# A change to a kernel

A Trainium2 kernel in raw Bass for eight cores. Each change is traced through the code before it is run; then its result is given, and at the end why.

## The inputs

From the reference program:

~~~python
D_MODEL = 2048
BATCH = 8
SEQ = 2048
DEPTH = 1
N_META = 16
POOL_WIDTH = D_MODEL // 2
POOL_WINDOWS = (2, 4, 8, 16)
N_POOL_GROUPS = len(POOL_WINDOWS)
POOL_GROUP_DIM = POOL_WIDTH // N_POOL_GROUPS
CONV_WIDTH = D_MODEL // 2
CONV_KERNEL = 31
D_FF = 4 * D_MODEL
IN_COLS = POOL_WIDTH + 2 * CONV_WIDTH + 2 * D_MODEL
RMS_EPS = 1e-6
LN_EPS = 1e-5
def setup_inputs(seed: int = 0) -> dict:
    key = jax.random.key(seed)
    ks = jax.random.split(key, 24)
    f32 = jnp.float32
    n = lambda k, shape, s: jax.random.normal(k, shape, f32) * s
    gain = lambda k, shape: 1.0 + 0.05 * jax.random.normal(k, shape, f32)
    return {
        "x": jax.random.normal(ks[0], (BATCH, SEQ, D_MODEL), f32),
        "meta": n(ks[1], (N_META, D_MODEL), 1.0),
        "g_pre_mix": gain(ks[2], (DEPTH, D_MODEL)),
        "w_in": n(ks[3], (DEPTH, D_MODEL, IN_COLS), D_MODEL ** -0.5),
        "w_pool_grp": n(ks[4], (DEPTH, N_POOL_GROUPS, POOL_GROUP_DIM, POOL_GROUP_DIM), POOL_GROUP_DIM ** -0.5),
        "pool_scale": gain(ks[5], (DEPTH, POOL_WIDTH)),
        "w_pool_out": n(ks[6], (DEPTH, POOL_WIDTH, D_MODEL), POOL_WIDTH ** -0.5),
        "w_dw": n(ks[7], (DEPTH, CONV_KERNEL, CONV_WIDTH), CONV_KERNEL ** -0.5),
        "b_dw": n(ks[8], (DEPTH, CONV_WIDTH), 0.02),
        "conv_ln_g": gain(ks[9], (DEPTH, CONV_WIDTH)),
        "conv_ln_b": n(ks[10], (DEPTH, CONV_WIDTH), 0.02),
        "w_conv_out": n(ks[11], (DEPTH, CONV_WIDTH, D_MODEL), CONV_WIDTH ** -0.5),
        "w_o": n(ks[12], (DEPTH, D_MODEL, D_MODEL), D_MODEL ** -0.5),
        "g_post_mix": gain(ks[13], (DEPTH, D_MODEL)),
        "g_pre_mlp": gain(ks[14], (DEPTH, D_MODEL)),
        "w_up": n(ks[15], (DEPTH, D_MODEL, D_FF), D_MODEL ** -0.5),
        "w_down": n(ks[16], (DEPTH, D_FF, D_MODEL), D_FF ** -0.5),
        "g_post_mlp": gain(ks[17], (DEPTH, D_MODEL)),
    }
~~~

## The kernel

This version passes the check below. Parts that the changes do not touch are left out, as marked.

~~~python
import contextlib
import numpy as np
import concourse.bass as bass
import concourse.mybir as mybir
from concourse.bass_utils import run_bass_kernel_spmd
F32 = mybir.dt.float32
BF16 = mybir.dt.bfloat16
AF = mybir.ActivationFunctionType
ALU = mybir.AluOpType
AX = mybir.AxisListType
D = 2048
SEQ = 2048
NMETA = 16
CW = 1024
KCONV = 31
TP = 1024
NPASS = SEQ // TP
RMS_EPS = 1e-6
# ... lines 19 to 30 left out
    def up(self, sem, *step):
        n = self.now.get(sem, 0) + 1
        self.now[sem] = n
        assert self.value.setdefault((sem,) + step, n) == n, (sem, step)
        return 1
    def at(self, sem, *step):
        if self.strict:
            return self.value[(sem,) + step]
        return self.value.get((sem,) + step, 1)
class Dry:
    def then_inc(self, sem, n):
        return self
    def wait_ge(self, sem, n):
        return self
    def step(self, *a, **k):
# ... lines 46 to 48 left out
def build_program():
    nc = bass.Bass("TRN2", target_bir_lowering=False, dynamic_dma_scratch_size=DMA_SCRATCH)
    def din(name, shape):
        return nc.dram_tensor(name, list(shape), F32, kind="ExternalInput").ap()
# ... lines 53 to 65 left out
    def sb(off, shape, dt, name):
        nbytes = int(np.prod(shape[1:])) * (2 if dt == BF16 else 4)
        cnt[0] += 1
        assert off + nbytes <= SB_END, (name, off, nbytes)
        return nc.alloc_sbuf_tensor_at(f"{name}_{cnt[0]}", list(shape), dt, offset=off).ap()
    ptr = [SB_BASE]
    def room(nbytes):
        at = ptr[0]
# ... lines 74 to 77 left out
    gpm, gpl, gqm, gql = (cst[:, 248 + 16 * i:264 + 16 * i] for i in range(4))
    psc, bdw, lng, lnb = (cst[:, 312 + 8 * i:320 + 8 * i] for i in range(4))
    ones_f = sb(room(512), [128, 128], F32, "ones")
    eps = sb(room(12), [128, 3], F32, "eps")
# ... lines 82 to 85 left out
    U0 = room(32768)
# ... lines 87 to 93 left out
    U = sb(U0, [128, 2, 16, 512], BF16, "u")
    F = sb(F0, [128, 2, 16, 512], F32, "f")
# ... lines 96 to 101 left out
    hsq = sb(H0, [128, 8, 512], F32, "hsq")
    vst = sb(H0 + 16384, [128, 2, TP], F32, "vst")
    sgst = sb(H0 + 24576, [128, 2, TP], F32, "sgst")
    aa = sb(A0, [128, 8, 1056], BF16, "aa")
    pA = sb(P0, [128, 8, TP], BF16, "pA")
    def piece(i, name):
# ... lines 108 to 114 stand in the diff
    e4 = [piece(i, f"e4{i}") for i in range(2)]
    hqs = [piece(2 + i, f"hqs{i}") for i in range(3)]
    NRS = 3
    rs = [piece(5 + i, f"rs{i}") for i in range(NRS)]
    x_r = [accY, accH]
    n_r = [r_o, piece(9, "rn1")]
    i_r = [r_o, piece(7, "ri1")]
# ... lines 122 to 126 left out
    uTm = sb(S0 + 1024, [128, 16, 16], BF16, "uTm")
    mss = sb(S0 + 1536, [128, 16], F32, "mss")
    mrt = sb(S0 + 1600, [128, 16], F32, "mrt")
    rowA = [cc[:, i, 0:512] for i in range(8)]
    rowB = [sb(H0 + 16384 + 2048 * i, [128, 512], F32, f"rowB{i}") for i in range(8)]
    rowX = [piece(2 + i, f"rowX{i}") for i in range(3)]
# ... lines 133 to 144 stand in the diff
        i = len(tiles)
        tile_no[name] = i
        tiles.append(src)
        slot_of.append(slot)
        slot_before.append(users[slot][-1] if users[slot] else None)
        users[slot].append(i)
        slot_use.append(len(users[slot]))
    after_conv, after_pool = {}, {}
    for s in range(NPASS):
        ahead = [((kind, s, t), w_in_d[IN_AT[kind] + t]) for kind, t in FRONT]
# ... lines 155 to 178 left out
    T = Counts()
    BK = {}
    with contextlib.ExitStack() as es:
        def semaphore(name):
            return es.enter_context(nc.semaphore("s_" + name))
        mm_done, act_done, dve_done = semaphore("mm_done"), semaphore("act_done"), semaphore("dve_done")
        tile_in = [semaphore(f"tile{i}") for i in range(8)]
        x0_in = [semaphore(f"x0_{i}") for i in range(8)]
        x1_in = [semaphore(f"x1_{i}") for i in range(4)]
# ... lines 188 to 196 left out
        def bank_of(*step):
            return banks[BK.get(step, 0)]
# ... lines 199 to 202 left out
        def tensor(e):
# ... lines 204 to 212 left out
            def next_bank(step, by):
                i = ring[0] % 6
                ring[0] += 1
                return take(i, step, by)
            def arrive(name):
                i = tile_no[name]
                e.wait_ge(tile_in[slot_of[i]], 16 * slot_use[i])
                return slots[slot_of[i]]
            def leave(name):
                T.value[("mm", "tile", tile_no[name])] = T.now["mm"]
            def group(step, by, w, n, c0, nk, rhs, pace=None, cols_n=512):
                bk = next_bank(step, by)
                for k in range(nk):
                    if pace is not None:
                        pace(k)
                    inst = e.matmul(bk[:, 0:cols_n], lhsT=w[:, k * n + c0:k * n + c0 + 128], rhs=rhs(k), start=(k == 0),
                                    stop=(k == nk - 1))
# ... lines 230 to 238 stand in the diff
                    for oc in range(2):
                        inst = e.matmul(bks[oc], lhsT=w[:, k * 256 + oc * 128:k * 256 + oc * 128 + 128], rhs=U[:, h, k, :],
                                        start=(k == 0), stop=(k == 15))
                        if k == 15:
                            inst.then_inc(mm_done, T.up("mm", *steps[oc]))
            def meta_group(kind, j, w, c0, i):
                step = ("m" + kind, j)
                bk = take(6 + i, step, "act")
                for k in range(16):
                    inst = e.matmul(bk[:, 0:16], lhsT=w[:, k * 256 + c0:k * 256 + c0 + 128], rhs=uTm[:, k, :],
                                    start=(k == 0), stop=(k == 15))
                inst.then_inc(mm_done, T.up("mm", *step))
            def ones_sum(step, acc, by, bk=6, n=512, c0=0):
                b = take(bk, step, by)
                e.matmul(b[:, c0:c0 + n], lhsT=ones_f, rhs=acc, start=True, stop=True).then_inc(
                    mm_done, T.up("mm", *step))
# ... lines 255 to 259 left out
                return lambda k: e.wait_ge(dve_done, T.at("dve", "u", s, h, k))
            def in_tile(kind, s, t, w, halves):
# ... lines 262 to 271 stand in the diff
                ones_sum(("lnq", s, h), acq, "dve", 7)
            for s in range(NPASS):
                if s == 0:
                    held = []
                    for kind, t in RAW:
# ... lines 277 to 304 stand in the diff
                        e.wait_ge(wgrp_in, 16)
                    for g in range(4):
                        e.wait_ge(dve_done, T.at("dve", "dsb", s, 2 * g + 1))
                        for h in range(2):
                            for dj in range(2):
                                bk = next_bank(("grp", s, 2 * g + dj, h), "act")
                                for kc in range(2):
                                    inst = e.matmul(bk, lhsT=wgrp[:, g, kc, dj * 128:(dj + 1) * 128],
# ... lines 313 to 322 stand in the diff
                    leave((kind, s, t))
# ... lines 324 to 335 stand in the diff
                        e.wait_ge(act_done, T.at("act", "grp", s, 7, 1))
                    for j in (2 * pr, 2 * pr + 1):
                        group(("ya", s, h, j), "dve", w, 512, (j % 4) * 128, 8, lambda k: pA[:, k, h * 512:(h + 1) * 512])
                    if pr % 2 == 1:
                        leave(("po", s, h, pr // 2))
                def convolved(h, pr):
                    w = arrive(("co", s, h, pr // 2))
                    for j in (2 * pr, 2 * pr + 1):
                        pace = None
                        if j == 0:
                            pace = lambda k: e.wait_ge(act_done, T.at("act", "pB", s, h, k))
                        group(("yb", s, h, j), "dve", w, 512, (j % 4) * 128, 8, lambda k: pB[h][k], pace)
                    if pr % 2 == 1:
# ... lines 349 to 373 stand in the diff
                    w = arrive(("up", s, q, t))
                    for oc in range(2):
                        for h in halves:
                            pace = None
                            if q == 0 and t == 0 and oc == 0:
                                pace = lambda k: e.wait_ge(act_done, T.at("act", "u2", s, h, k))
                            group(("up", s, q, 2 * t + oc, h), "act", w, 256, oc * 128, 16, lambda k: U[:, h, k, :], pace)
                            if q == 0 and t == 0 and oc == 0 and h == 0:
                                e.wait_ge(dve_done, T.at("dve", "ay", s, 1, 15))
# ... lines 383 to 385 left out
                def dn_tile(q, t, halves):
                    w = arrive(("dn", s, q, t))
                    for oc in range(2):
                        for h in halves:
                            pace = None
                            if t == 0 and oc == 0:
                                pace = lambda k: e.wait_ge(dve_done, T.at("dve", "hid", s, q, k, h))
# ... lines 393 to 414 left out
                for g, (h, c0, n) in enumerate(groups(s)):
                    for t in range(8):
                        w = arrive(("dn", s, 3, t))
                        for oc in range(2):
                            pace = None
                            if t == 0 and oc == 0 and c0 == 0:
                                pace = lambda k: e.wait_ge(dve_done, T.at("dve", "hid", s, 3, k, h))
# ... lines 422 to 432 left out
        def scalar(e):
            def root(step, dst, n=512, bias=eps[:, 0:1]):
                e.wait_ge(mm_done, T.at("mm", *step))
                e.activation(out=dst, in_=bank_of(*step)[:, 0:n], func=AF.Sqrt, scale=1.0 / D,
                             bias=bias).then_inc(act_done, T.up("act", *step))
            def x_square(h, k):
                n = h * 16 + k
                if k == 0:
                    dst = xsq0[h]
                else:
                    if n >= 8 and (n - 8) % 16:
                        e.wait_ge(dve_done, T.at("dve", "a0", (n - 8) // 16, (n - 8) % 16))
                    dst = hsq[:, n % 8, :]
                e.activation(out=dst, in_=F[:, h, k, :], func=AF.Square).then_inc(act_done, T.up("act", "q0", h, k))
            e.wait_ge(dve_done, T.at("dve", "consts"))
            e.wait_ge(cst_in, 16)
            for k in range(16):
                e.wait_ge(x0_in[k // 2], 16)
# ... lines 451 to 469 stand in the diff
                half = slice(h * 512, (h + 1) * 512)
                if kind == "v":
                    if j >= 2:
                        e.wait_ge(dve_done, T.at("dve", "glu", s, j - 2))
                    e.activation(out=vst[:, j % 2, half], in_=bk, func=AF.Copy).then_inc(
                        act_done, T.up("act", "v", s, j, h))
                elif kind == "g":
                    if j >= 2:
                        e.wait_ge(dve_done, T.at("dve", "glu", s, j - 2))
                    e.activation(out=sgst[:, j % 2, half], in_=bk, func=AF.Sigmoid).then_inc(
                        act_done, T.up("act", "g", s, j, h))
                elif kind == "z":
# ... lines 482 to 487 left out
                    e.activation(out=zx[j % 4][:, 15 + h * 512:527 + h * 512], in_=bk, func=AF.Copy).then_inc(
                        act_done, T.up("act", "z", s, j, h))
                else:
# ... lines 491 to 497 left out
                    e.activation(out=(gsa if kind == "ga" else gsb)[h][:, j, :], in_=bk, func=AF.Sigmoid).then_inc(
                        act_done, T.up("act", kind, s, j, h))
            def meta_evict(kind, j):
                e.wait_ge(mm_done, T.at("mm", "m" + kind, j))
                bk = bank_of("m" + kind, j)
                if kind == "v":
                    e.activation(out=vm[:, j, :], in_=bk[:, 0:16], func=AF.Copy).then_inc(act_done, T.up("act", "mv", j))
                elif kind == "g":
                    e.activation(out=sgm[:, j, :], in_=bk[:, 0:16], func=AF.Sigmoid).then_inc(
                        act_done, T.up("act", "mg", j))
# ... lines 508 to 513 stand in the diff
                    e.wait_ge(dve_done, T.at("dve", "lnscale", s, 0, 7))
                if j >= 3:
                    e.wait_ge(dve_done, T.at("dve", "acq", s, h, j - 2))
                e.activation(out=acq if j == 0 else csq[j % 2], in_=cc[:, j, h * 512:(h + 1) * 512],
                             func=AF.Square).then_inc(act_done, T.up("act", "csq", s, h, j))
            def ln_root(s, h):
                e.wait_ge(dve_done, T.at("dve", "lnq", s, h))
                e.activation(out=acq, in_=acq, func=AF.Sqrt, bias=eps[:, 1:2]).then_inc(act_done, T.up("act", "lnsd", s, h))
            def ln_silu(s, h, j):
                e.wait_ge(dve_done, T.at("dve", "lnscale", s, h, j))
                e.activation(out=pB[h][j], in_=cc[:, j, h * 512:(h + 1) * 512], func=AF.Silu, scale=lng[:, j:j + 1],
# ... lines 525 to 540 stand in the diff
                                 scale=wdw[:, j * KCONV:j * KCONV + 1], bias=bdw[:, j:j + 1]).then_inc(
                        act_done, T.up("act", "tap0", s, j))
                def group_evict():
                    for g in range(4):
                        for h in range(2):
                            e.wait_ge(mm_done, T.at("mm", "grp", s, 2 * g + 1, h))
                            for dj in range(2):
                                j = 2 * g + dj
# ... lines 549 to 570 stand in the diff
                    if s > 0 and (kind, t) == ("v", 0):
                        root(("NF", s - 1, 1), e4[1], bias=0.0)
                    if s > 0 and (kind, t) == ("z", 1):
                        first_tap(0)
                        first_tap(1)
# ... lines 576 to 594 stand in the diff
                    conv_square(s, 1, j)
                def y_evict(h, oc):
                    e.wait_ge(mm_done, T.at("mm", "y", s, h, oc))
                    if oc == 0:
                        e.wait_ge(dve_done, T.at("dve", "m", s, h, 15))
                    bk = bank_of("y", s, h, oc)
                    e.activation(out=F[:, h, oc, :], in_=bk, func=AF.Copy).then_inc(act_done, T.up("act", "yc", s, h, oc))
# ... lines 602 to 607 stand in the diff
                    if k == 0:
                        if h == 0:
                            e.wait_ge(mm_done, T.at("mm", "NO", s, 1))
                    elif n >= 3:
                        e.wait_ge(dve_done, T.at("dve", "hqn", s, n - 3))
                    e.activation(out=(accY, accH)[h] if k == 0 else hqs[n % 3], in_=F[:, h, k, :],
                                 func=AF.Square).then_inc(act_done, T.up("act", "hq", s, h, k))
                def relu(q, jj, h, n):
                    e.wait_ge(mm_done, T.at("mm", "up", s, q, jj, h))
                    if n >= NRS:
                        e.wait_ge(dve_done, T.at("dve", "rs", s, n - NRS))
# ... lines 619 to 638 stand in the diff
                n = 1
                for i in range(16):
# ... lines 641 to 657 left out
                for oc in range(16):
                    for h in range(2):
                        e.wait_ge(mm_done, T.at("mm", "dn", s, 0, oc, h))
                        e.activation(out=F[:, h, oc, :], in_=bank_of("dn", s, 0, oc, h), func=AF.Copy).then_inc(
                            act_done, T.up("act", "dn", s, 0, oc, h))
                for q in range(1, 4):
                    for jj in range(16):
# ... lines 665 to 667 left out
                        if q == 1 and jj == 1:
                            for h in range(2):
                                e.wait_ge(mm_done, T.at("mm", "NH", s, h))
                                e.activation(out=e4[h], in_=bank_of("NH", s, h), func=AF.Square,
                                             scale=4.0 * RMS_EPS ** 0.5 / D, bias=eps[:, 2:3]).then_inc(
# ... lines 673 to 685 left out
                for g, (h, c0, w) in enumerate(groups(s)):
                    for oc in range(16):
                        part = F[:, h, oc, c0:c0 + w]
                        e.wait_ge(dve_done, T.at("dve", "dn3", s, g, oc, "sum"))
                        e.activation(out=bank_of("dn3", s, g, oc)[:, 0:w], in_=part, func=AF.Square).then_inc(
                            act_done, T.up("act", "fq", s, g, oc))
                        if s == LAST:
                            e.activation(out=part, in_=part, func=AF.Copy, scale=gql[:, oc:oc + 1]).then_inc(
# ... lines 694 to 700 left out
        def vector(e):
            def add(out, a, b, *step):
                return e.tensor_tensor(out=out, in0=a, in1=b, op=ALU.add).then_inc(dve_done, T.up("dve", *step))
            def inverse(r, *step):
                e.wait_ge(act_done, T.at("act", *step))
                e.reciprocal(out=r, in_=r).then_inc(dve_done, T.up("dve", "inv", *step))
                e.wait_ge(dve_done, T.at("dve", "inv", *step))
            e.memset(ones_f, 1.0)
            e.memset(eps[:, 0:1], RMS_EPS)
            e.memset(eps[:, 1:2], LN_EPS)
# ... lines 711 to 717 stand in the diff
                acc = xsq0[h]
                e.wait_ge(act_done, T.at("act", "q0", h, k))
                if k > 1:
                    e.wait_ge(dve_done, T.at("dve", "a0", h, k - 1))
                add(acc, acc, hsq[:, (h * 16 + k) % 8, :], "a0", h, k)
# ... lines 723 to 728 stand in the diff
                half = slice(h * 512, (h + 1) * 512)
                for j in range(2):
                    e.wait_ge(mm_done, T.at("mm", kind, 0, j, h))
                    if kind == "z":
                        e.wait_ge(dve_done, T.at("dve", "u", 0, 0, 4))
                        out = zx[j][:, 15 + h * 512:527 + h * 512]
                    else:
# ... lines 736 to 774 stand in the diff
                                           op0=ALU.mult, op1=ALU.mult).then_inc(dve_done, T.up("dve", "fr", s, h, k))
                if k > 0:
# ... lines 777 to 780 left out
            def last_tail(g, i):
# ... lines 782 to 784 left out
                e.tensor_tensor(out=part, in0=part, in1=e4[h][:, c0:c0 + w].unsqueeze(1).broadcast_to([128, 4, w]),
                                op=ALU.mult).then_inc(dve_done, T.up("dve", "fr", LAST, g, i))
# ... lines 787 to 790 left out
            for s in range(NPASS):
# ... lines 792 to 795 left out
                def glu(j):
                    if s == 0:
                        e.wait_ge(act_done, T.at("act", "mv", j))
                        e.wait_ge(act_done, T.at("act", "mg", j))
                        e.tensor_tensor(out=halo_a[:, j, 14:30], in0=vm[:, j, :], in1=sgm[:, j, :], op=ALU.mult).then_inc(
                            dve_done, T.up("dve", "gluM", j))
                    if s == 0 and j < 2:
# ... lines 803 to 809 stand in the diff
                        e.wait_ge(dve_done, T.at("dve", "gluM", j))
                    e.tensor_copy(out=aa[:, j, 0:30], in_=halo_a[:, j, :]).then_inc(dve_done, T.up("dve", "ahalo", s, j))
# ... lines 812 to 831 left out
                def half_taps(h, js, n0, n1):
                    for n in range(n0, min(n1, (KCONV - 1) * len(js))):
                        tap(js[n % len(js)], 1 + n // len(js), h * 512, 512)
# ... lines 835 to 854 left out
                def sum_c(h, j):
                    half = slice(h * 512, (h + 1) * 512)
# ... lines 857 to 865 left out
                def ln_stats(h):
# ... lines 867 to 875 left out
                def ln_shift(h, j):
                    half = slice(h * 512, (h + 1) * 512)
                    e.tensor_tensor(out=cc[:, j, half], in0=cc[:, j, half], in1=acs, op=ALU.subtract).then_inc(
                        dve_done, T.up("dve", "lnshift", s, h, j))
                def ln_scale(h, j):
                    half = slice(h * 512, (h + 1) * 512)
                    e.wait_ge(dve_done, T.at("dve", "lnshift", s, h, j))
                    e.tensor_tensor(out=cc[:, j, half], in0=cc[:, j, half], in1=acq, op=ALU.mult).then_inc(
                        dve_done, T.up("dve", "lnscale", s, h, j))
                def gate_a(h, pr):
                    ring = sa[h]
                    for j in (2 * pr, 2 * pr + 1):
                        e.wait_ge(mm_done, T.at("mm", "ya", s, h, j))
                        if j >= len(ring):
                            e.wait_ge(dve_done, T.at("dve", "m", s, h, j - len(ring)))
                        e.tensor_tensor(out=ring[j % len(ring)], in0=bank_of("ya", s, h, j), in1=gsa[h][:, j, :],
                                        op=ALU.mult).then_inc(dve_done, T.up("dve", "ya", s, h, j))
# ... lines 893 to 928 left out
                def square_hid(q, jj, h, n):
                    e.wait_ge(act_done, T.at("act", "up", s, q, jj, h))
                    e.tensor_tensor(out=hid[:, jj, h * 512:(h + 1) * 512], in0=rs[n % NRS], in1=rs[n % NRS],
                                    op=ALU.mult).then_inc(dve_done, T.up("dve", "hid", s, q, jj, h))
# ... lines 933 to 960 left out
                sum_q(0, 5)
                sum_c(0, 6)
# ... lines 963 to 969 stand in the diff
                inverse(acq, "lnsd", s, 0)
                for j in range(9):
                    if j < 8:
# ... lines 973 to 1006 stand in the diff
                    if oc < 9:
                        chain(0, 8 + oc)
                inverse(r_o, "NO", s, 1)
# ... lines 1010 to 1103 left out
                    e.wait_ge(mm_done, T.at("mm", "tile", slot_before[i]))
# ... lines 1105 to 1238 left out
~~~

## The check

Each version is built for the chip and then run in the instruction-level simulator with its race detector on. The run must end, and the outputs must be finite and agree with the reference within bounds. A version can fail by a data race, a semaphore race, a deadlock, NaN or inf, wrong values, a read of memory that it has not written, or a refusal by the build. The simulator fills memory that was never written with NaN and refuses most reads of bytes that still belong to an earlier tile. The race detector takes semaphore waits and drains, with what follows from them, as order. Queue order serves between TensorE's matmuls and transposes, except in the row-tile case below; on another engine it does not order a compute instruction's write after an earlier compute instruction's read, whatever the distance. It also counts as data races, when nothing orders them, two engines on one PSUM bank and 32-partition quadrant, reads included; two matmuls from different row tiles of one tiling mode into one bank and quadrant; and two Pool instructions in which different Q7 cores both read or both write the same 16 partitions, the cores being counted from each operand's start partition. A wait on an engine's compute instruction covers its earlier compute instructions. Most reads of SBUF or PSUM bytes last written under another tensor's name are refused, padding included.

## Change 1, to the kernel above

~~~diff
--- before.py
+++ after.py
@@ -108,7 +108,8 @@
         return sb(S0 + 2048 * i, [128, 512], F32, name)
     acs, acq = piece(0, "acs"), piece(1, "acq")
     csq = [piece(2 + i, f"csq{i}") for i in range(2)]
-    sa = [[piece(4 + i, f"sa{i}") for i in range(2)], [piece(i, f"sb{i}") for i in (4, 5, 2, 3)]]
+    sa = [[sb(U0 + 16384 * (1 - h) + 2048 * i, [128, 512], F32, f"sa{h}{i}") for i in range(8)] for h in range(2)]
+    idle = piece(4, "idle")[:, 0:1]
     tb = [piece(6 + i, f"tb{i}") for i in range(2)]
     pt = [sb(S0 + 8192 + 4160 * i, [128, 1040], F32, f"pt{i}") for i in range(2)]
     accY, accH, r_o = piece(8, "accY"), piece(9, "accH"), piece(10, "ro")
@@ -133,12 +134,17 @@
     rowV = [piece(2 + i, f"rowV{i}") for i in range(6)]
     rowU = sb(U0, [128, 16, 512], F32, "rowU")
     banks = [nc.alloc_psum_tensor(f"pb{i}", [128, 512], F32).ap() for i in range(8)]
-    GATES = [(kind, t) for t in range(8) for kind in ("ga", "gb") if (kind, t) != ("gb", 1)]
-    FRONT = [("v", 0), ("g", 0), ("z", 0), ("z", 1), ("gb", 1), ("v", 1), ("g", 1), ("z", 2), ("z", 3), ("v", 2),
+    GATES = [(kind, t) for t in range(8) for kind in ("ga", "gb") if (kind, t) not in (("gb", 1), ("gb", 2))]
+    FRONT = [("v", 0), ("g", 0), ("z", 0), ("z", 1), ("gb", 1), ("gb", 2), ("v", 1), ("g", 1), ("z", 2), ("z", 3), ("v", 2),
              ("g", 2), ("v", 3), ("g", 3)] + GATES
     FULL, LATE = (0, 1, 2, 3, 4, 5), (6, 7)
     IN_AT = {"z": 0, "v": 4, "g": 8, "ga": 12, "gb": 20}
-    RAW = FRONT[:3]
+    RAW, NEXT = FRONT[:3], FRONT[3:6]
+    SUMS_AT = {0: (16, 0), 1: (15, 3)}
+    SQUARES_AT = {0: {(3, 3): (0, 1), (8, 3): (2, 3), (13, 0): (4, 5), (15, 3): (6, 7)},
+                  1: {(3, 3): (0, 1), (8, 3): (2, 3), (12, 3): (4, 5), (15, 1): (6, 7)}}
+    ROOT_AT = {0: (16, 1), 1: (16, 0)}
+    AHEAD = 3
     tiles, tile_no, slot_of, slot_use, slot_before = [], {}, [], [], []
     users = [[] for _ in range(8)]
     def add_tile(name, src, slot):
@@ -230,9 +236,9 @@
                 inst.then_inc(mm_done, T.up("mm", *step))
             def raw_tile(kind, h, w):
                 steps = [(kind, 0, oc, h) for oc in range(2)]
-                bks = [next_bank(step, "dve") for step in steps]
+                bks = [next_bank(step, "act" if h == 1 and kind != "z" else "dve") for step in steps]
                 for k in range(16):
-                    if kind == "v" and h == 0:
+                    if kind == "v" and (h == 0 or k < 8):
                         e.wait_ge(dve_done, T.at("dve", "ux", h, k))
                     elif kind == "v":
                         e.wait_ge(act_done, T.at("act", "ux", h, k))
@@ -262,10 +268,12 @@
                 for h in halves:
                     for oc in range(2):
                         group((kind, s, 2 * t + oc, h), "act", w, 256, oc * 128, 16, lambda k: U[:, h, k, :], u_pace(s, h))
-            def in_tile_pairs(kind, s, t, w):
+            def in_tile_pairs(kind, s, t, w, n_gate):
                 for oc in range(2):
                     for h in range(2):
                         group((kind, s, 2 * t + oc, h), "act", w, 256, oc * 128, 16, lambda k: U[:, h, k, :], u_pace(s, h))
+                        if (n_gate, 2 * oc + h) == SUMS_AT[s]:
+                            ln_sums(s, 0)
             def ln_sums(s, h):
                 e.wait_ge(dve_done, T.at("dve", "acq", s, h, 7))
                 ones_sum(("lns", s, h), acs, "dve", 6)
@@ -277,28 +285,31 @@
                         w = arrive((kind, 0, t))
                         held.append(w)
                         raw_tile(kind, 0, w)
-                        if kind == "g":
+                        if kind == "v":
                             e.wait_ge(dve_done, T.at("dve", "a0", 0, 15))
                             ones_sum(("N1", 0, 0), accY, "act")
                             e.wait_ge(dve_done, T.at("dve", "mss"))
                             ones_sum(("NM",), mss, "act", 7, 16)
                     for (kind, t), w in zip(RAW, held):
                         raw_tile(kind, 1, w)
-                        if kind == "g":
-                            e.wait_ge(dve_done, T.at("dve", "a0", 1, 15))
-                            ones_sum(("N1", 0, 1), accH, "act")
                     e.wait_ge(dve_done, T.at("dve", "uTm"))
                     for (kind, t), w in zip(RAW, held):
                         for oc in range(2):
                             meta_group(kind, oc, w, oc * 128, oc)
                         leave((kind, 0, t))
-                    pair = [(kind, t, arrive((kind, 0, t))) for kind, t in FRONT[3:5]]
-                    for h in range(2):
-                        for kind, t, w in pair:
-                            in_tile(kind, 0, t, w, (h,))
-                    for oc in range(2):
-                        meta_group("z", 2 + oc, pair[0][2], oc * 128, oc)
-                    for kind, t, w in pair:
+                    three = []
+                    for kind, t in NEXT:
+                        w = arrive((kind, 0, t))
+                        three.append(w)
+                        in_tile(kind, 0, t, w, (0,))
+                        if kind == "z":
+                            e.wait_ge(dve_done, T.at("dve", "a0", 1, 15))
+                            ones_sum(("N1", 0, 1), accH, "act")
+                    for (kind, t), w in zip(NEXT, three):
+                        in_tile(kind, 0, t, w, (1,))
+                        if kind == "z":
+                            for oc in range(2):
+                                meta_group("z", 2 + oc, w, oc * 128, oc)
                         leave((kind, 0, t))
                 def group_maps():
                     if s == 0:
@@ -313,10 +324,12 @@
                                                     rhs=pA[:, 2 * g + kc, h * 512:(h + 1) * 512], start=(kc == 0),
                                                     stop=(kc == 1))
                                 inst.then_inc(mm_done, T.up("mm", "grp", s, 2 * g + dj, h))
-                n_gate = 1 if s == 0 else 0
-                for kind, t in FRONT[5 if s == 0 else 0:]:
+                n_gate = 2 if s == 0 else 0
+                for kind, t in FRONT[6 if s == 0 else 0:]:
                     w = arrive((kind, s, t))
-                    in_tile_pairs(kind, s, t, w)
+                    if kind in ("ga", "gb"):
+                        n_gate += 1
+                    in_tile_pairs(kind, s, t, w, n_gate if kind in ("ga", "gb") else 0)
                     if s == 0 and kind in ("v", "g", "z"):
                         for oc in range(2):
                             meta_group(kind, 2 * t + oc, w, oc * 128, oc)
@@ -324,12 +337,8 @@
                     if s > 0 and (kind, t) == ("v", 0):
                         e.wait_ge(dve_done, T.at("dve", "af", s - 1, 1, 15))
                         ones_sum(("NF", s - 1, 1), accH, "act")
-                    if kind in ("ga", "gb"):
-                        n_gate += 1
-                        if n_gate == 11:
-                            group_maps()
-                        if n_gate == (15 if s == 0 else 14):
-                            ln_sums(s, 0)
+                    if (kind, t) == FRONT[-6]:
+                        group_maps()
                 def pooled(h, pr):
                     w = arrive(("po", s, h, pr // 2))
                     if pr == 0 and h == 0:
@@ -349,25 +358,27 @@
                         leave(("co", s, h, pr // 2))
                 def out_tile(h, t):
                     w = arrive(("wo", s, h, t))
-                    if t == 0:
-                        e.wait_ge(dve_done, T.at("dve", "m", s, h, 15))
                     for oc in range(2):
-                        group(("y", s, h, 2 * t + oc), "dve", w, 256, oc * 128, 16, lambda k: U[:, h, k, :])
+                        pace = None
+                        if t == 0 and oc == 0:
+                            pace = lambda k: e.wait_ge(dve_done, T.at("dve", "m", s, h, k))
+                        group(("y", s, h, 2 * t + oc), "dve", w, 256, oc * 128, 16, lambda k: U[:, h, k, :], pace)
                     leave(("wo", s, h, t))
-                for pr in range(8):
-                    pooled(0, pr)
-                    convolved(0, pr)
+                def branches(h):
+                    for pr in range(8 + AHEAD):
+                        if pr < 8:
+                            pooled(h, pr)
+                        if h == 1 and pr == 1:
+                            e.wait_ge(dve_done, T.at("dve", "ay", s, 0, 15))
+                            ones_sum(("NO", s, 0), accY, "act", 6)
+                        if pr >= AHEAD - 1 and pr - AHEAD + 1 < 8:
+                            convolved(h, pr - AHEAD + 1)
+                branches(0)
                 for t in range(8):
                     out_tile(0, t)
-                    if t == 6:
+                    if t == 5:
                         ln_sums(s, 1)
-                pooled(1, 0)
-                e.wait_ge(dve_done, T.at("dve", "ay", s, 0, 15))
-                ones_sum(("NO", s, 0), accY, "act", 6)
-                for pr in range(8):
-                    if pr < 7:
-                        pooled(1, pr + 1)
-                    convolved(1, pr)
+                branches(1)
                 for t in range(8):
                     out_tile(1, t)
                 def up_tile(q, t, halves):
@@ -451,19 +462,22 @@
                 x_square(0, k)
             e.wait_ge(meta_in, 16)
             e.activation(out=msq, in_=metaT, func=AF.Square).then_inc(act_done, T.up("act", "msq"))
+            root(("N1", 0, 0), i_r[0])
+            root(("NM",), mrt, 16)
             for k in range(8):
                 e.wait_ge(x1_in[k // 4], 16)
-                e.activation(out=U[:, 1, k, :], in_=F[:, 1, k, :], func=AF.Copy, scale=gpm[:, k:k + 1]).then_inc(
-                    act_done, T.up("act", "ux", 1, k))
-            root(("N1", 0, 0), i_r[0])
-            root(("NM",), mrt, 16)
+                x_square(1, k)
             for k in range(8, 16):
                 e.wait_ge(x1_in[k // 4], 16)
                 e.activation(out=U[:, 1, k, :], in_=F[:, 1, k, :], func=AF.Copy, scale=gpm[:, k:k + 1]).then_inc(
                     act_done, T.up("act", "ux", 1, k))
-            for k in range(16):
+            for k in range(8, 16):
                 x_square(1, k)
-            root(("N1", 0, 1), i_r[1])
+            for kind, held in (("v", vst), ("g", sgst)):
+                for j in range(2):
+                    e.wait_ge(mm_done, T.at("mm", kind, 0, j, 1))
+                    e.activation(out=held[:, j, 512:1024], in_=bank_of(kind, 0, j, 1), func=AF.Copy).then_inc(
+                        act_done, T.up("act", kind, 0, j, 1))
             def in_evict(kind, s, j, h):
                 e.wait_ge(mm_done, T.at("mm", kind, s, j, h))
                 bk = bank_of(kind, s, j, h)
@@ -508,6 +522,8 @@
                 else:
                     e.activation(out=halo_z[:, j, :], in_=bk[:, 1:16], func=AF.Copy).then_inc(
                         act_done, T.up("act", "mz", j))
+            def ready(func):
+                e.activation(out=idle, in_=eps[:, 0:1], func=func)
             def conv_square(s, h, j):
                 e.wait_ge(dve_done, T.at("dve", "tap", s, j, h, KCONV - 1))
                 if j == 0 and h == 1:
@@ -525,16 +541,6 @@
                              bias=lnb[:, j:j + 1]).then_inc(act_done, T.up("act", "pB", s, h, j))
             n_hq = 0
             for s in range(NPASS):
-                if s == 0:
-                    for h in range(2):
-                        for j in range(2):
-                            e.wait_ge(dve_done, T.at("dve", "g", 0, j, h))
-                            half = slice(h * 512, (h + 1) * 512)
-                            e.activation(out=sgst[:, j, half], in_=sgst[:, j, half], func=AF.Sigmoid).then_inc(
-                                act_done, T.up("act", "g", 0, j, h))
-                    for kind, t in RAW:
-                        for j in range(2):
-                            meta_evict(kind, j)
                 def first_tap(j):
                     e.wait_ge(dve_done, T.at("dve", "ahalo", s, j if j < 4 else 7))
                     e.activation(out=cc[:, j, :], in_=aa[:, j, 0:TP], func=AF.Identity,
@@ -549,22 +555,40 @@
                                 e.activation(out=pA[:, j, h * 512:(h + 1) * 512], in_=bank_of("grp", s, j, h),
                                              func=AF.Copy, scale=psc[:, j:j + 1]).then_inc(
                                     act_done, T.up("act", "grp", s, j, h))
-                n_gate = 0
                 if s == 0:
                     for h in range(2):
-                        for kind, t in FRONT[3:5]:
+                        for kind, t in NEXT:
                             for oc in range(2):
                                 in_evict(kind, 0, 2 * t + oc, h)
+                            if kind == "z" and h == 0:
+                                root(("N1", 0, 1), i_r[1])
+                        for j in range(2):
+                            e.wait_ge(dve_done, T.at("dve", "g", 0, j, h))
+                            half = slice(h * 512, (h + 1) * 512)
+                            e.activation(out=sgst[:, j, half], in_=sgst[:, j, half], func=AF.Sigmoid).then_inc(
+                                act_done, T.up("act", "gs", 0, j, h))
                         if h == 0:
-                            first_tap(0)
-                            first_tap(1)
+                            for kind, t in RAW:
+                                for j in range(2):
+                                    meta_evict(kind, j)
                     for oc in range(2):
                         meta_evict("z", 2 + oc)
-                    n_gate = 1
-                for kind, t in FRONT[5 if s == 0 else 0:]:
+                    first_tap(0)
+                    first_tap(1)
+                n_gate = 2 if s == 0 else 0
+                for kind, t in FRONT[6 if s == 0 else 0:]:
+                    gate = kind in ("ga", "gb")
+                    if gate:
+                        n_gate += 1
                     for oc in range(2):
                         for h in range(2):
                             in_evict(kind, s, 2 * t + oc, h)
+                            if gate:
+                                at = (n_gate, 2 * oc + h)
+                                for j in SQUARES_AT[s].get(at, ()):
+                                    conv_square(s, 0, j)
+                                if at == ROOT_AT[s]:
+                                    ln_root(s, 0)
                     if s == 0 and kind in ("v", "g", "z"):
                         for oc in range(2):
                             meta_evict(kind, 2 * t + oc)
@@ -576,19 +600,11 @@
                     if (kind, t) == ("z", 3):
                         first_tap(2)
                         first_tap(3)
-                    if kind in ("ga", "gb"):
-                        n_gate += 1
-                        if n_gate in (4, 6):
-                            first_tap(n_gate)
-                            first_tap(n_gate + 1)
-                        square_at = {3: 0, 8: 2, 12: 4, 15 if s == 0 else 13: 6}
-                        if n_gate in square_at:
-                            j = square_at[n_gate]
-                            conv_square(s, 0, j)
-                            conv_square(s, 0, j + 1)
-                        if n_gate == 11:
-                            group_evict()
-                ln_root(s, 0)
+                    if gate and n_gate in (4, 6):
+                        first_tap(n_gate)
+                        first_tap(n_gate + 1)
+                    if (kind, t) == FRONT[-6]:
+                        group_evict()
                 for j in range(8):
                     ln_silu(s, 0, j)
                 for j in range(6):
@@ -602,6 +618,8 @@
                     e.activation(out=bk, in_=bk, func=AF.Square).then_inc(act_done, T.up("act", "yq", s, h, oc))
                 def mlp_in(h, k):
                     e.wait_ge(dve_done, T.at("dve", "h", s, h, k))
+                    if h == 0 and k == 0:
+                        e.wait_ge(dve_done, T.at("dve", "m", s, 1, 15))
                     e.activation(out=U[:, h, k, :], in_=F[:, h, k, :], func=AF.Copy, scale=gpl[:, k:k + 1]).then_inc(
                         act_done, T.up("act", "u2", s, h, k))
                 def h_square(h, k, n):
@@ -619,20 +637,23 @@
                     e.activation(out=rs[n % NRS], in_=bank_of("up", s, q, jj, h), func=AF.Relu).then_inc(
                         act_done, T.up("act", "up", s, q, jj, h))
                 for oc in range(16):
+                    if oc == 12:
+                        ln_root(s, 1)
+                        ready(AF.Silu)
                     y_evict(0, oc)
-                    if oc == 11:
+                    if oc == 9:
                         for j in LATE:
                             conv_square(s, 1, j)
-                ln_root(s, 1)
-                for j in range(8):
-                    ln_silu(s, 1, j)
+                    if oc == 11:
+                        ready(AF.Sqrt)
+                    if oc >= 12:
+                        for j in (2 * oc - 24, 2 * oc - 23):
+                            ln_silu(s, 1, j)
+                ready(AF.Sqrt)
                 root(("NO", s, 0), r_o)
-                for k in range(7):
-                    mlp_in(0, k)
                 for oc in range(16):
                     y_evict(1, oc)
-                    if oc < 9:
-                        mlp_in(0, 7 + oc)
+                    mlp_in(0, oc)
                 n = 0
                 relu(0, 0, 0, 0)
                 root(("NO", s, 1), r_o)
@@ -711,7 +732,10 @@
             e.memset(eps[:, 2:3], 4.0 * RMS_EPS ** 1.5)
             e.memset(halo_a, 0.0).then_inc(dve_done, T.up("dve", "consts"))
             def raw_u(h, k):
-                e.wait_ge(x0_in[k // 2], 16)
+                if h == 0:
+                    e.wait_ge(x0_in[k // 2], 16)
+                else:
+                    e.wait_ge(x1_in[k // 4], 16)
                 e.tensor_scalar(out=U[:, h, k, :], in0=F[:, h, k, :], scalar1=gpm[:, k:k + 1], scalar2=None,
                                 op0=ALU.mult).then_inc(dve_done, T.up("dve", "ux", h, k))
             def x_sum(h, k):
@@ -723,6 +747,8 @@
             def scaled(h, k):
                 if k == 0:
                     e.wait_ge(mm_done, T.at("mm", "z", 0, 1, h))
+                if h == 1 and k == 8:
+                    e.wait_ge(act_done, T.at("act", "q0", 1, 15))
                 e.scalar_tensor_tensor(out=U[:, h, k, :], in0=F[:, h, k, :], scalar=gpm[:, k:k + 1], in1=i_r[h],
                                        op0=ALU.mult, op1=ALU.mult).then_inc(dve_done, T.up("dve", "u", 0, h, k))
             def raw_evict(kind, h):
@@ -736,39 +762,48 @@
                         out = (vst if kind == "v" else sgst)[:, j, half]
                     e.tensor_tensor(out=out, in0=bank_of(kind, 0, j, h), in1=i_r[h], op=ALU.mult).then_inc(
                         dve_done, T.up("dve", kind, 0, j, h))
+            def raw_scaled(kind):
+                held = vst if kind == "v" else sgst
+                for j in range(2):
+                    e.wait_ge(act_done, T.at("act", kind, 0, j, 1))
+                    e.tensor_tensor(out=held[:, j, 512:1024], in0=held[:, j, 512:1024], in1=i_r[1], op=ALU.mult).then_inc(
+                        dve_done, T.up("dve", kind, 0, j, 1))
             e.wait_ge(cst_in, 16)
             for k in range(16):
                 raw_u(0, k)
-                if k >= 10:
-                    x_sum(0, k - 9)
-            for k in range(7, 16):
-                x_sum(0, k)
+                if k >= 2:
+                    x_sum(0, k - 1)
+            x_sum(0, 15)
             e.wait_ge(act_done, T.at("act", "msq"))
             e.tensor_reduce(out=mss, in_=msq.rearrange("p k t -> p t k"), axis=AX.X, op=ALU.add).then_inc(
                 dve_done, T.up("dve", "mss"))
             inverse(i_r[0], "N1", 0, 0)
             raw_evict("v", 0)
-            raw_evict("g", 0)
             inverse(mrt, "NM")
             e.tensor_tensor(out=msq, in0=metaT, in1=mrt.unsqueeze(1).broadcast_to([128, 16, 16]), op=ALU.mult).then_inc(
                 dve_done, T.up("dve", "mscale"))
             e.wait_ge(dve_done, T.at("dve", "mscale"))
             e.tensor_tensor(out=uTm, in0=msq, in1=gpm.unsqueeze(2).broadcast_to([128, 16, 16]), op=ALU.mult).then_inc(
                 dve_done, T.up("dve", "uTm"))
+            raw_evict("g", 0)
+            for k in range(8):
+                raw_u(1, k)
+                if k >= 2:
+                    x_sum(1, k - 1)
             for k in range(5):
                 scaled(0, k)
             raw_evict("z", 0)
+            x_sum(1, 7)
             for k in range(5, 16):
                 scaled(0, k)
-                x_sum(1, k - 4)
-            for k in range(12, 16):
+            for k in range(8, 16):
                 x_sum(1, k)
             inverse(i_r[1], "N1", 0, 1)
-            raw_evict("v", 1)
-            raw_evict("g", 1)
+            raw_evict("z", 1)
             for k in range(16):
                 scaled(1, k)
-            raw_evict("z", 1)
+            raw_scaled("g")
+            raw_scaled("v")
             def tail(s, h, k):
                 if k < 16:
                     e.scalar_tensor_tensor(out=F[:, h, k, :], in0=F[:, h, k, :], scalar=gql[:, k:k + 1], in1=e4[h],
@@ -803,7 +838,10 @@
                         e.wait_ge(dve_done, T.at("dve", "v", s, j, 1))
                     else:
                         e.wait_ge(act_done, T.at("act", "v", s, j, 1))
-                    e.wait_ge(act_done, T.at("act", "g", s, j, 1))
+                    if s == 0 and j < 2:
+                        e.wait_ge(act_done, T.at("act", "gs", s, j, 1))
+                    else:
+                        e.wait_ge(act_done, T.at("act", "g", s, j, 1))
                     e.tensor_tensor(out=aa[:, j, 30:1054], in0=vst[:, j % 2, :], in1=sgst[:, j % 2, :],
                                     op=ALU.mult).then_inc(dve_done, T.up("dve", "glu", s, j))
                     if s == 0:
@@ -963,7 +1001,7 @@
                 sum_c(0, 7)
                 sum_q(0, 6)
                 sum_q(0, 7)
-                ahead = 4 if s == 0 else 16
+                ahead = 4 if s == 0 else 14
                 half_taps(1, LATE, 0, ahead)
                 ln_stats(0)
                 half_taps(1, LATE, ahead, ahead + 4)
@@ -973,34 +1011,42 @@
                         ln_shift(0, j)
                     if j > 0:
                         ln_scale(0, j - 1)
+                n = ahead + 4
+                for pr in range(AHEAD):
+                    gate_a(0, pr)
                 for pr in range(8):
-                    gate_a(0, pr)
+                    gate_b(0, pr)
+                    if pr + AHEAD < 8:
+                        gate_a(0, pr + AHEAD)
                     if 1 <= pr < 6:
                         sum_c(1, pr)
                         sum_q(1, pr)
-                    else:
-                        half_taps(1, LATE, ahead + 4 + 2 * (pr if pr == 0 else pr - 5), ahead + 6 + 2 * (pr if pr == 0 else pr - 5))
-                    gate_b(0, pr)
+                    half_taps(1, LATE, n, n + (2 if 1 <= pr < 6 else 3))
+                    n += 2 if 1 <= pr < 6 else 3
                 for oc in range(16):
-                    half_taps(1, LATE, ahead + 10 + 5 * oc, ahead + 15 + 5 * oc)
+                    half_taps(1, LATE, n, n + 4)
+                    n += 4
+                    if oc == 12:
+                        ln_stats(1)
+                        inverse(acq, "lnsd", s, 1)
+                    if oc >= 12:
+                        for j in range(2 * oc - 24, 2 * oc - 22 + (1 if oc == 15 else 0)):
+                            if j < 8:
+                                ln_shift(1, j)
+                            if j > 0:
+                                ln_scale(1, j - 1)
                     y_sum(0, oc)
                     if oc == 9:
                         for j in LATE:
                             sum_c(1, j)
                             sum_q(1, j)
-                ln_stats(1)
-                gate_a(1, 0)
-                inverse(acq, "lnsd", s, 1)
-                for j in range(9):
-                    if j < 8:
-                        ln_shift(1, j)
-                    if j > 0:
-                        ln_scale(1, j - 1)
+                for pr in range(AHEAD):
+                    gate_a(1, pr)
                 inverse(r_o, "NO", s, 0)
                 for pr in range(8):
-                    if pr < 7:
-                        gate_a(1, pr + 1)
                     gate_b(1, pr)
+                    if pr + AHEAD < 8:
+                        gate_a(1, pr + AHEAD)
                     chain(0, pr)
                 for oc in range(16):
                     y_sum(1, oc)
~~~

### Trace

**Step 1. Hunks in order.**
- `sa[h]` becomes eight 2048-byte pieces in the other half of `U`. `idle` is one column of piece 4.
- `GATES`/`FRONT` reorder ("gb",2). `NEXT`, `SUMS_AT`, `SQUARES_AT`, `ROOT_AT` and `AHEAD` are new.
- `raw_tile`: v and g of h=1 are freed by Act; `ux` waits for k<8 go to DVE.
- PE start of pass 0: N1/NM sums move after v, N1(0,1) moves into the z tile, and the NEXT tiles run h=0 then h=1.
- PE gates: the position of `ln_sums` and the condition for `group_maps` change. `branches` uses AHEAD=3, and `out_tile` is paced on `m`.
- Act start: roots, squares and raw evictions of v/g h=1. The sigmoid counts become "gs", and `meta_evict` of RAW moves.
- Act gates: squares and root by table. y phase: `ln_root`, silu and `ready` move; `mlp_in` waits on m(1,15).
- DVE start: `raw_u(1,·)`, sums, `raw_scaled`. `glu` waits on "gs". The branch and y loops are rewritten.

**Step 2. `sa` inside `U`.** One half of `U` is 16*512*2 = 16384 bytes, and eight pieces are 8*2048 = 16384. `sa[0]` covers half 1, `sa[1]` half 0. gate_a(0,0) waits `T.at("mm", "ya", s, 0, 0)`. PE issues that after every in-tile, and MATMULs complete in program order, as the Trainium skill's tensor engine page says, so the reads of `U[:, 1]` are over. gate_a(1,0) waits ya(1,0), after out_tile(0,7), the last read of half 0. The u2 writes on Act wait for `("dve", "m", s, 1, 15)`. Bytes are read under the name that last wrote them.

**Step 3. Branch order.** PE: ya0..5 take six banks, yb0,1 reuse the banks of ya0,1, then ya6,7, yb2,3. DVE: gate_a 0,1,2, gate_b 0, gate_a 3, gate_b 1. The orders agree. The last trips (pr = 8, 9 on PE) run only `convolved` 6 and 7, and DVE's pr = 6, 7 run gate_b alone.

**Step 4. LATE taps and LN of h=1.** There are 60 taps. For s=0, n starts at 8; the branch loop adds 3+10+6 = 19, giving 27. After oc=8 it is 27+36 = 63, so all taps precede the sums at oc=9. PE's `ln_sums(s, 1)` after t=5 has y10, y11 before it, whose banks are freed by y4, y5. At oc=12 DVE does `ln_stats(1)` and waits for lnsd; Act issues `ln_root(s, 1)` before `y_evict(0, 12)`. Act's silu 1 needs lnscale 1, which DVE reaches at oc=13 after y_sum(0,12); Act has evicted y12 by then. At oc=15, range(6, 9) ends with scale 7. No cycle here.

**Step 5. `idle`.** Nobody reads it. The first `ready(AF.Sqrt)` and `ready(AF.Silu)` write the same column on Act with only `ln_root` between, and before the second Act waits for no increment that covers the first write. The check's text names write after read, not write after write, so this stays a minor doubt. The third call follows a silu wait that reaches back past `y_evict(0, 12)`, so the second is covered.

**Step 6. Raw banks in pass 0.** Ring: v h0 banks 0,1; g h0 2,3; z h0 4,5; v h1 0,1; g h1 2,3; z h1 4,5. DVE frees v and g of h0, then z after `scaled(0, 4)`. Act frees v/g h1 with `T.up("act", kind, 0, j, 1)`, needing only those matmuls. NEXT h0: z takes 0,1; gb1 takes 2,3; gb2 takes 4,5, freed by DVE's `raw_evict("z", 1)`. That needs i_r[1], from Act's root after z's evictions, and N1(0,1) is issued right after z's tile. This ring has no cycle by itself.

**Step 7. Do the meta banks 6 and 7 survive the moved `meta_evict`?** After the RAW h=1 tiles PE runs, before `three = []`:
`for (kind, t), w in zip(RAW, held): for oc in range(2): meta_group(kind, oc, w, oc * 128, oc)`, and each does `bk = take(6 + i, step, "act")`.
- mv0 takes bank 6 (previous user N1(0,0), freed by Act's root); mv1 takes bank 7 (previous user NM, also rooted).
- mg0 takes bank 6 again. Its previous user is ("mv", 0), freed by Act under `T.up("act", "mv", j)`.
- mg1, mz0 and mz1 repeat this.

The body of `take` is left out. Its `by` argument names the freeing engine, and `meta_evict` waits only on mm, so only a wait in `take` could protect mv0 from the mg0 matmuls.

**Step 8. Where does Act now evict mv0?** Old order: sigmoids, then `meta_evict` over RAW, then `in_evict` of FRONT[3:5]. New order: the h=1 raw evictions of v and g, then
`for h in range(2): for kind, t in NEXT: for oc in range(2): in_evict(kind, 0, 2 * t + oc, h)`, with `meta_evict` of RAW under `if h == 0:` after that loop and after two sigmoids.
The first trip is in_evict("z", 0, 2, 0), whose first line is `e.wait_ge(mm_done, T.at("mm", "z", 0, 2, 0))`. The increment comes from PE's `in_tile(kind, 0, t, w, (0,))` inside `for kind, t in NEXT:`, issued after all six meta groups.

**Step 9. Closing the cycle.** PE at mg0 waits for act_done to reach the value of ("mv", 0). Between Act's last raw eviction and that value lie six NEXT evictions, root N1(0,1), two "gs" activations, then mv0. Act at the first NEXT eviction waits for mm_done to reach z(0,2,0), which comes after mg0, mg1, mz0, mz1 in PE's queue. DVE cannot help: it raises neither act_done nor mm_done. PE waits for Act and Act for PE on every schedule. The value cannot be met by other increments, since Act stands still.

**Step 10. Remaining start places.** `raw_u(1, k)` on DVE waits `x1_in[k // 4]`, and Act's `ux` for k≥8 is separate. `x_square(1, k)` waits a0(0, 8+k) for k≥1; n=24 skips its wait, but a0(0,9) already covers hsq slot 0's reader. `scaled(1, k)` waits z(0,1,1), and from k=8 also q0(1,15), which covers Act's `ux` writes. `glu` waits "gs", raised for both halves. None comes before the stall as a certain fault.

**Step 11. Weighing.** The cycle in steps 7 to 9 is certain if `take` waits, as its arguments imply; if it did not, bank 6 would be a data race instead. The `idle` pair ranks well below. The forecast is a deadlock near the start of pass 0, with PE at the second meta group of bank 6 and Act at the first NEXT eviction.

Verdict before the run: it deadlocks (chance of passing: 4 in 100).

### Result

The version deadlocked.

~~~text
DeadlockException: Deadlock detected!
simulate(): machine quiescent with 5 timeline(s) still parked — deadlock:
  Core 0: PE waits for ACT, ACT waits for PE.
  Core 0: PE is stuck at I-428 (EventSemaphore, just before kernel.py:254): s_act_done (Sem101) is 47 and must be >= 57. ACT I-16704 (Activation, kernel.py:502) would add 1, but comes 2 instructions after I-16702, where ACT is stuck; 1107 more instructions would add to it.
  Core 0: ACT is stuck at I-16702 (EventSemaphore, just before kernel.py:502): s_mm_done (Sem100) is 16 and must be >= 21. PE I-444 (Matmult, kernel.py:254) would add 1, but comes 16 instructions after I-428, where PE is stuck; 1009 more instructions would add to it.
  Core 0: SP is stuck at I-24313 (EventSemaphore, just before kernel.py:1191): s_mm_done (Sem100) is 16 and must be >= 189. PE I-444 (Matmult, kernel.py:254) would add 1, but comes 16 instructions after I-428, where PE is stuck; 1009 more instructions would add to it.
  Core 0: DVE is stuck at I-19375 (EventSemaphore, just before kernel.py:727): s_act_done (Sem101) is 47 and must be >= 50. ACT I-16704 (Activation, kernel.py:502) would add 1, but comes 2 instructions after I-16702, where ACT is stuck; 1107 more instructions would add to it.
  Core 0: PL is stuck at I-23794 (EventSemaphore, just before kernel.py:1156): s_mm_done (Sem100) is 16 and must be >= 18. PE I-444 (Matmult, kernel.py:254) would add 1, but comes 16 instructions after I-428, where PE is stuck; 1009 more instructions would add to it.
~~~

## Trying a fix

Steps 7 to 9 found it: PE at mg0 has 47 and needs 57, mv0's place after six evictions, the root and two "gs". ACT has mm_done 16 and needs 21, `z(0,2,0)`. The RAW meta evictions must precede NEXT's, which also frees bank 6 for `N1(0,1)`.

~~~diff
--- before.py
+++ after.py
@@ -557,4 +557,7 @@
                                     act_done, T.up("act", "grp", s, j, h))
                 if s == 0:
+                    for kind, t in RAW:
+                        for j in range(2):
+                            meta_evict(kind, j)
                     for h in range(2):
                         for kind, t in NEXT:
@@ -568,8 +571,4 @@
                             e.activation(out=sgst[:, j, half], in_=sgst[:, j, half], func=AF.Sigmoid).then_inc(
                                 act_done, T.up("act", "gs", 0, j, h))
-                        if h == 0:
-                            for kind, t in RAW:
-                                for j in range(2):
-                                    meta_evict(kind, j)
                     for oc in range(2):
                         meta_evict("z", 2 + oc)
~~~

mv0 now raises act_done to 48, right after the raw evictions, and the six meta evictions follow PE's order. Their input `uTm` needs nothing later from Act. The root of `N1(0,1)` becomes 56. Remaining risks are the two unordered writes of `idle`, and early NEXT evictions into buffers whose places are left out, such as `zx`, while x sums still run. Those could show a race that the stall hid. Chance of passing: 66 in 100.

The patched version failed with a data race.

~~~text
RaceCondition: Single-core race (core 0)
WRITE(idle_68_110) without proper synchronization with prior op WRITE(idle_68_110) which is Activation instruction #250, but this WRITE is only synchronized with Activation instructions through #249.
Prior Instruction I-17140 : ACT Activation out=[dt.float32@idle_68_110_set:[[512, 128], [1, 1]]] in=[dt.float32@eps_3_45_set:[[3, 128], [1, 1]], 0, 1, 0] func=ActivationFunctionType.Sqrt 
Current Instruction I-17143 : ACT Activation out=[dt.float32@idle_68_110_set:[[512, 128], [1, 1]]] in=[dt.float32@eps_3_45_set:[[3, 128], [1, 1]], 0, 1, 0] func=ActivationFunctionType.Silu 
~~~

### A second try, on top of the first

The first fault is gone: pass 0 now reaches the y phase, and a race that the stall hid shows. Step 5 named it as a minor doubt. I-17140, `ready(AF.Sqrt)` at oc 11, is Activation #250; I-17143 is `ready(AF.Silu)` at oc 12, and both write column 0 of `idle`. Between them stands `ln_root(s, 1)`, whose wait on DVE's lnq likely covers Act only through #249, the square of `y_evict(0, 11)`, which DVE needed for `y_sum(0, 11)`. The change's new `ready` has no increment, and Act's queue order does not serve. A repair that keeps both writes must either order them or give them different bytes. Different columns need no wait and move no count, so each of the three calls gets its own column of piece 4, the third likewise.

~~~diff
--- before.py
+++ after.py
@@ -110,5 +110,5 @@
     csq = [piece(2 + i, f"csq{i}") for i in range(2)]
     sa = [[sb(U0 + 16384 * (1 - h) + 2048 * i, [128, 512], F32, f"sa{h}{i}") for i in range(8)] for h in range(2)]
-    idle = piece(4, "idle")[:, 0:1]
+    idle = piece(4, "idle")
     tb = [piece(6 + i, f"tb{i}") for i in range(2)]
     pt = [sb(S0 + 8192 + 4160 * i, [128, 1040], F32, f"pt{i}") for i in range(2)]
@@ -523,6 +523,6 @@
                     e.activation(out=halo_z[:, j, :], in_=bk[:, 1:16], func=AF.Copy).then_inc(
                         act_done, T.up("act", "mz", j))
-            def ready(func):
-                e.activation(out=idle, in_=eps[:, 0:1], func=func)
+            def ready(func, i=0):
+                e.activation(out=idle[:, i:i + 1], in_=eps[:, 0:1], func=func)
             def conv_square(s, h, j):
                 e.wait_ge(dve_done, T.at("dve", "tap", s, j, h, KCONV - 1))
@@ -639,5 +639,5 @@
                     if oc == 12:
                         ln_root(s, 1)
-                        ready(AF.Silu)
+                        ready(AF.Silu, 1)
                     y_evict(0, oc)
                     if oc == 9:
@@ -649,5 +649,5 @@
                         for j in (2 * oc - 24, 2 * oc - 23):
                             ln_silu(s, 1, j)
-                ready(AF.Sqrt)
+                ready(AF.Sqrt, 2)
                 root(("NO", s, 0), r_o)
                 for oc in range(16):
~~~

The three writes of a pass now touch separate bytes, still inside piece 4, so no space is added. Between passes many waits on later Act work cover each column, and `hqs[2]` is written only after DVE has waited for the root that follows the third call. What remains is the rest of the reworked order, pass 1 above all: the `sa` pieces inside `U`, the moved sums and the `AHEAD` loops, none of which has run yet in pass 1. Chance of passing: 77 in 100.

The patched version passed the check.

The run confirms both patches together, pass 1 included; the first alone stopped at the race, the second was not run without the first, and the patched version was not run on a chip. They cure both faults without a new wait. Given up is only the change's place for the RAW meta evictions, behind the NEXT evictions of half 0. That the wait on DVE's lnq covers Act through #249 by way of `y_sum(0, 11)` rests on the left-out body of `y_sum`; the try says only "likely".

## Why change 1 failed

The rule comes from the code and the first message: an eviction that frees a bank must not stand behind a wait on a PE increment that PE issues after reusing that bank. The kernel before the change kept it by running `meta_evict` over `RAW` before `in_evict` of `FRONT[3:5]`.

The second rule comes from the second message: two writes of the same bytes by two ACT instructions need, for the detector, a wait or a drain that orders the second after the first, even when nothing reads the bytes. Before the change there was no `ready` and no `idle`, so no such pair existed.

A chip would hang on the first fault too: the Trainium skill's page on debugging hangs lists unsatisfiable semaphore waits as a cause. The value in `idle` is never read, so the second would not by itself change an output: the separate columns remove the reported conflict, but they do not mend a wrong value.

The trace in hindsight. The forecast was right, by the true cause. Steps 7 to 9 decided it. Step 7 rested on the unprinted body of `take`, and PE's wait confirms it.

Step 5 saw the pair in `idle` that failed next, but weighed it too low: the detector does report a write after a write on ACT. The patched version gives each of the three calls its own column. Step 5's cover for the second write leans on the unprinted `y_sum`, and no run tested it, because the columns now differ.

Step 3 is false in "DVE's pr = 6, 7 run gate_b alone": `gate_a` last runs at pr = 4, but half 0 also runs `half_taps` there, and half 1 `chain`. Step 1 lists `ready` among the calls that move, but the change adds it. Step 10 is false in "waits a0(0, 8+k) for k≥1": that holds for k = 1 to 7, while k = 9 to 15 wait for a0(1, k-8).

To carry over. When evictions are moved on one engine's queue, list the PE groups that reuse the bank, and check that no wait placed before the freeing eviction needs an increment PE issues after that reuse; counting both semaphores up to the move shows the cycle. Under this check, two scratch writes to the same bytes need order even when nobody reads them, or each needs bytes of its own.
